# A change to a kernel

A Trainium2 kernel in Tile. Each change is traced through the code before it is run; then its result is given, and at the end why.

## The inputs

From the reference program:

~~~python
D_MODEL = 1024
BATCH = 1
SEQ = 1024
DEPTH = 2
N_MIXERS = 2
N_MLSTM_LAYERS = (DEPTH + N_MIXERS - 1) // N_MIXERS
N_ATTN_LAYERS = DEPTH // N_MIXERS
MLSTM_HEADS = 4
MLSTM_QK_DIM = D_MODEL // (2 * MLSTM_HEADS)
MLSTM_V_DIM = D_MODEL // MLSTM_HEADS
MLSTM_CHUNK = 128
MLSTM_N_GATES = 4 * MLSTM_HEADS
MLSTM_IN_WIDTH = 2 * MLSTM_HEADS * MLSTM_QK_DIM + 2 * D_MODEL + MLSTM_N_GATES
FGATE_BIAS_LO = 3.0
FGATE_BIAS_HI = 6.0
ATTN_HEAD_DIM = 64
ATTN_Q_HEADS = D_MODEL // ATTN_HEAD_DIM
ATTN_KV_HEADS = 4
ATTN_GROUP = ATTN_Q_HEADS // ATTN_KV_HEADS
WINDOW = 128
ATTN_BLOCK = 128
ATTN_IN_WIDTH = (ATTN_Q_HEADS + 2 * ATTN_KV_HEADS) * ATTN_HEAD_DIM
ROPE_THETA = 10000.0
D_FF = -(-(8 * D_MODEL) // (3 * 256)) * 256
EPS = 1e-6
kernel_name = "bidir_mlstm_swa_hybrid_trunk"
_drawn_inputs = setup_inputs
def setup_inputs(seed: int = 0) -> dict:
    key = jax.random.key(seed)
    ks = jax.random.split(key, 16)
    f32 = jnp.float32
    def w(k, shape, fan_in):
        return jax.random.normal(k, shape, f32) * (fan_in ** -0.5)
    x = jax.random.normal(ks[0], (BATCH, SEQ, D_MODEL), f32)
    positions = jnp.broadcast_to(jnp.arange(SEQ, dtype=jnp.int32), (BATCH, SEQ))
    norm_mix_w = 1.0 + 0.02 * jax.random.normal(ks[1], (DEPTH, D_MODEL), f32)
    norm_ffn_w = 1.0 + 0.02 * jax.random.normal(ks[2], (DEPTH, D_MODEL), f32)
    norm_final_w = 1.0 + 0.02 * jax.random.normal(ks[3], (D_MODEL,), f32)
    mlstm_w_in = w(ks[4], (N_MLSTM_LAYERS, D_MODEL, MLSTM_IN_WIDTH), D_MODEL)
    fbias = jnp.linspace(FGATE_BIAS_LO, FGATE_BIAS_HI, MLSTM_HEADS, dtype=f32)
    base = jnp.stack([jnp.zeros_like(fbias), fbias, jnp.zeros_like(fbias), fbias], axis=0)
    mlstm_b_gate = (base[None] + 0.1 * jax.random.normal(ks[5], (N_MLSTM_LAYERS, 4, MLSTM_HEADS), f32)
                    ).reshape(N_MLSTM_LAYERS, MLSTM_N_GATES)
    mlstm_norm_w = 1.0 + 0.02 * jax.random.normal(ks[6], (N_MLSTM_LAYERS, D_MODEL), f32)
    mlstm_w_out = w(ks[7], (N_MLSTM_LAYERS, D_MODEL, D_MODEL), D_MODEL)
    attn_w_in = w(ks[8], (N_ATTN_LAYERS, D_MODEL, ATTN_IN_WIDTH), D_MODEL)
    attn_sink = 0.5 * jax.random.normal(ks[9], (N_ATTN_LAYERS, ATTN_Q_HEADS), f32)
    attn_w_out = w(ks[10], (N_ATTN_LAYERS, ATTN_Q_HEADS * ATTN_HEAD_DIM, D_MODEL), ATTN_Q_HEADS * ATTN_HEAD_DIM)
    ffn_w_in = w(ks[11], (DEPTH, D_MODEL, 2 * D_FF), D_MODEL)
    ffn_w_out = w(ks[12], (DEPTH, D_FF, D_MODEL), D_FF)
    return {"x": x, "positions": positions, "norm_mix_w": norm_mix_w, "norm_ffn_w": norm_ffn_w,
            "norm_final_w": norm_final_w, "mlstm_w_in": mlstm_w_in, "mlstm_b_gate": mlstm_b_gate,
            "mlstm_norm_w": mlstm_norm_w, "mlstm_w_out": mlstm_w_out, "attn_w_in": attn_w_in,
            "attn_sink": attn_sink, "attn_w_out": attn_w_out, "ffn_w_in": ffn_w_in,
            "ffn_w_out": ffn_w_out}
def setup_inputs(seed=0):
    import zlib
    import numpy as np
    out = dict(_drawn_inputs(seed))
    spreads = {}
    factors = {'norm_ffn_w': 2.905,
     'norm_final_w': 8.987,
     'mlstm_norm_w': 4.691,
     'attn_sink': 64.0,
     'attn_w_in': 2.725,
     'attn_w_out': 2.731}
    for name, (base, spread) in spreads.items():
        noise = np.random.default_rng([zlib.crc32(name.encode()), seed]).standard_normal(out[name].shape)
        drawn = base * np.exp(spread * noise) if base else spread * noise
        out[name] = __import__('jax').numpy.asarray(drawn.astype(out[name].dtype))
    for name, factor in factors.items():
        out[name] = (out[name] * factor).astype(out[name].dtype)
    return out
~~~

## The kernel

This version passes the check below. Parts that the changes do not touch are left out, as marked.

~~~python
import math
from contextlib import ExitStack, contextmanager
from fractions import Fraction
import numpy as np
import concourse.bass as bass
import concourse.tile as tile
from concourse import mybir
from concourse._compat import with_exitstack
from concourse.masks import make_identity
F32 = mybir.dt.float32
F32R = mybir.dt.float32r
I32 = mybir.dt.int32
# ... lines 13 to 16 left out
P = 128
S = 1024
D = 1024
KT = D // P
HALF = 512
NH = 4
DV = 256
VX = DV + 2
NC = 8
DFF = 2816
NF = DFF // P
EPS = 1e-6
NEG = -3.0e38
SLAB = 2 * S
# ... lines 31 to 37 stand in the diff
MAGIC = 12582912.0
TWO_PI = 6.283185307179586
def _pieces(n, bits):
    rest = Fraction("6.28318530717958647692528676655900576839433879875021164194988918461563281257")
    out = []
    for _ in range(n):
        step = Fraction(2) ** (math.floor(math.log2(float(rest))) - bits + 1)
        q = (rest / step).__floor__() * step
# ... lines 46 to 51 stand in the diff
        m()
        while n < len(fill) * (i + 1) // len(main):
            fill[n]()
            n += 1
def three(pairs):
    return [(l[a], r[b]) for a, b in ((0, 0), (0, 1), (1, 0)) for l, r in pairs]
class Pair:
    def __init__(self, tiles):
        self.tiles = tiles
    def __getitem__(self, key):
        rows, cols = key
        a, b = cols.start or 0, cols.stop or SLAB
# ... lines 64 to 66 left out
class Trunk:
    def __init__(self, ctx, tc, h):
# ... lines 69 to 73 left out
        dram = ctx.enter_context(tc.tile_pool(name="keep", bufs=1, space=DRAM))
        self.ykeep = [dram.tile([P, SLAB], F32, name=f"ykeep{i}") for i in range(6)]
        self.hkeep = [[[dram.tile([P, S], F32, name=f"hkeep{i}_{p}_{j}") for j in range(4)] for p in range(NP)] for i in range(2)]
        self.gkeep = dram.tile([4, NH, S], F32, name="gkeep")
        self.xkeep = [dram.tile([P, S], F32, name=f"xkeep{d}") for d in range(KT)]
# ... lines 79 to 84 left out
    def nm(self, s):
        self.n += 1
        return f"{s}_{self.n}"
    @contextmanager
    def phase(self, name, n_t2, banks, spare=0):
        tc = self.tc
        with tc.tile_pool(name=name, bufs=2) as tmp:
            with tc.tile_pool(name=name + "p", bufs=2, space=PSUM) as ps:
                self.tmp, self.n_t2, self.ps, self.banks, self.spare = tmp, n_t2, ps, banks, spare
# ... lines 94 to 99 stand in the diff
        return self.tmp.tile(shape, dtype, name=self.nm(tag), tag=tag, bufs=bufs)
    def t2(self, dtype=F32):
        return self.t([P, HALF], dtype, "t2", self.n_t2)
    def bank(self, tag):
        return self.ps.tile([P, HALF], F32, name=self.nm(tag), tag=tag, bufs=self.banks[tag])
    def setup(self):
        nc, c = self.nc, self.const
        self.nw = c.tile([P, 6, KT], F32, name="nw")
# ... lines 108 to 116 left out
    def sources(self):
        h = self.h
        cols = lambda src: [src[:, o:o + D] for o in range(0, src.shape[-1], D)]
        out = [h["m_gate"]]
        for u in range(3 * NH):
            out += cols(h["m_in"][u])
        for u in range(4):
            out += cols(h["m_out"][u])
        ffn = [[], []]
        for i in range(2):
# ... lines 127 to 134 stand in the diff
        for u in range(4):
            att += cols(h["a_out"][u])
        return out + ffn[0] + att + ffn[1]
    def feed(self, srcs):
        def load(i):
# ... lines 140 to 147 stand in the diff
        yield
        for j in range(1, AHEAD):
            load(j)
        for i in range(len(srcs)):
            load(i + AHEAD)
            yield ready.pop(0)
# ... lines 154 to 160 stand in the diff
            nc.scalar.activation(hi[:, c], r[:, c], AF.Copy)
            (nc.vector if fast else nc.gpsimd).tensor_tensor(lo[:, c], r[:, c], hi[:, c].bitcast(F32), op=ALU.subtract)
        return hi, lo
    def w(self, fast=False):
        return self.cut_tiles.pop() if self.cut_tiles else self.cut(fast=fast)
# ... lines 166 to 171 stand in the diff
    def split_scaled(self, hi, lo, src, scale):
        self.nc.scalar.activation(hi, src, AF.Copy, scale=scale)
        self.nc.vector.scalar_tensor_tensor(
            lo, src, scale, hi.bitcast(F32), op0=ALU.mult, op1=ALU.subtract
        )
    def mm3(self, out, pairs, start=True, stop=True):
        jobs = three(pairs)
        for i, (l, r) in enumerate(jobs):
# ... lines 180 to 183 left out
    def product(self, pairs, done, n, rows=P, cols=HALF, bank="mm"):
        st = {}
        def part(i):
            if i == 0:
                p = pairs()
                st["ps"] = self.bank(bank)[:rows, :cols]
# ... lines 190 to 197 left out
    def load_x(self, src):
        self.x = [self.unit(name="x") for _ in range(KT)]
        for half in range(2):
            o = slice(half * HALF, (half + 1) * HALF)
            for d in range(KT):
                self.nc.sync.dma_start(self.x[d][:, o], src[d][:, o])
    def keep_x(self, d):
        self.nc.scalar.dma_start(self.xkeep[d], self.x[d])
# ... lines 206 to 209 left out
    def norm_begin(self, which, kind="plain"):
        self.which = which
        self.seen = [0, 0]
        self.kind = kind
        self.R = self.const.tile([P, S], F32, name=self.nm("R"), tag="R", bufs=1)
        self.rcol = self.const.tile([P, NC], F32, name=self.nm("rcol"), tag="rcol", bufs=1)
        if kind == "plain":
            self.hn = [[None] * KT for _ in range(2)]
        if kind == "forms":
            self.forms = []
# ... lines 220 to 227 left out
    def norm_square(self, d, half):
# ... lines 229 to 235 left out
        sq = self.t2()
        nc.scalar.activation(sq, x, AF.Square)
        eng = nc.vector if n == KT - 1 else nc.gpsimd
        eng.tensor_tensor(acc, acc, sq, op=ALU.add)
    def norm_split_row(self, d):
        for i, name in enumerate(("hnh", "hnl")):
            self.hn[i][d] = self.unit(F32R, name)
        self.split_scaled(self.hn[0][d], self.hn[1][d], self.x[d], self.nw[:, self.which, d:d + 1])
    def norm_square_row(self, d):
        nc = self.nc
        if not self.seen[0]:
            nc.scalar.activation(self.R, self.x[d], AF.Square)
        else:
            sq = self.unit(name="sq")
            nc.scalar.activation(sq, self.x[d], AF.Square)
            nc.vector.tensor_tensor(self.R, self.R, sq, op=ALU.add)
        self.seen = [n + 1 for n in self.seen]
    def norm_direct(self, half):
        nc = self.nc
        V, G = nc.vector, nc.gpsimd
        a, b = (self.slab() for _ in range(2))
        for d in range(KT):
# ... lines 258 to 261 left out
            else:
                G.tensor_tensor(sq, x, x, op=ALU.mult)
        V.tensor_tensor(a[:, :S], a[:, :S], b[:, :S], op=ALU.add)
        G.tensor_tensor(a[:, S:], a[:, S:], b[:, S:], op=ALU.add)
# ... lines 266 to 269 left out
    def norm_add(self, d, half):
        if self.kind == "plain":
            self.norm_split(d, half)
        self.norm_square(d, half)
    def norm_forms(self, i):
        nc = self.nc
        V, A, G = nc.vector, nc.scalar, nc.gpsimd
        xa, xb = self.x[i], self.x[i + 4]
        wa, wb = (self.nw[:, self.which, d:d + 1] for d in (i, i + 4))
        lo_, hi_ = slice(0, HALF), slice(HALF, S)
        f1 = self.unit(F32R, "f1")
        self.split_scaled(f1[:, lo_], f1[:, hi_], xa[:, lo_], wa)
# ... lines 282 to 290 stand in the diff
        V.scalar_tensor_tensor(t34[:, lo_], xb[:, hi_], wb, ya[:, hi_], op0=ALU.mult, op1=ALU.subtract)
        V.scalar_tensor_tensor(t34[:, hi_], xb[:, lo_], wb, t12[:, hi_], op0=ALU.mult, op1=ALU.subtract)
        self.split(*f12, t12)
        f34 = pair("f34")
        self.split(*f34, t34)
        two = lambda f, c: (f[0][:, c], f[1][:, c])
        self.forms.append({
            "b11": (f1[:, lo_], f1[:, hi_]), "b21": two(f23, lo_), "b22": two(f23, hi_),
            "t1": two(f12, lo_), "t2": two(f12, hi_), "t3": two(f34, lo_), "t4": two(f34, hi_),
        })
    def rsqrt(self, out, ss, n, tag, w):
# ... lines 302 to 306 left out
        for _ in range(2):
# ... lines 308 to 310 left out
    def norm_sums(self, half):
        nc = self.nc
        pss = self.bank("mx")
# ... lines 314 to 319 left out
    def spread(self, t, n):
        nc = self.nc
        hi, lo = (self.t2(F32R)[:, :n] for _ in range(2))
        for j in range(n // P):
            o = slice(j * P, (j + 1) * P)
            r = self.rcol[:, t // P + j:t // P + j + 1]
            nc.vector.tensor_scalar(hi[:, o], self.ident, r, None, op0=ALU.mult)
            nc.vector.scalar_tensor_tensor(
                lo[:, o], self.ident, r, hi[:, o].bitcast(F32), op0=ALU.mult, op1=ALU.subtract
            )
        rb = self.bank("mx")[:, :n]
        nc.tensor.matmul(rb, lhsT=self.ones_r, rhs=hi, start=True, stop=False)
        nc.tensor.matmul(rb, lhsT=self.ones_r, rhs=lo, start=False, stop=True)
# ... lines 333 to 361 left out
    def last_out(self, t, n):
# ... lines 363 to 367 left out
        w = [self.nw[:, self.which, k:k + 1] for k in range(KT)]
# ... lines 369 to 373 left out
        for k in range(KT):
# ... lines 375 to 379 left out
    def norm_end(self):
        sums = lambda: [self.norm_sums(half) for half in range(2)]
        rows = lambda: [self.norm_rows(half) for half in range(2)]
        self.pending = [sums, rows]
    def settle(self):
        if self.pending:
            self.pending.pop(0)()
    def Rv(self, half):
        return self.R[:, half * HALF:(half + 1) * HALF]
    def dense_pairs(self, w, half, m=P):
        hi, lo = w
        return [((hi[:, k * m:(k + 1) * m], lo[:, k * m:(k + 1) * m]), self.hnv(k, half)) for k in range(KT)]
    def dense(self, w, half, m=P, bank="mm"):
        box = []
        for f in self.product(lambda: self.dense_pairs(w, half, m), box.append, 1, rows=m, bank=bank):
            f()
        return box[0]
    def v_parts(self, done):
        st = {}
        def part(c, j, n, i):
# ... lines 400 to 402 left out
            if j == 0 and i == 0:
                st[c] = self.bank("mm")[:, :DV]
            w = st["w"][j]
            pairs = []
            for k in range(4):
                x, e = self.hnv(4 * j + k, half), k * DV
                pairs.append(((x[0][:, o:o + P], x[1][:, o:o + P]), (w[0][:, e:e + DV], w[1][:, e:e + DV])))
            jobs = three(pairs)
# ... lines 411 to 414 left out
                )
            if j == 1 and i == n - 1:
                done(c, st[c])
        order = [(0, 0), (1, 0), (0, 1), (1, 1)] + [(c, j) for c in range(2, NC) for j in range(2)]
        return [lambda c=c, j=j, i=i: part(c, j, 2, i) for c, j in order for i in range(2)]
    def left(self, m=HALF):
# ... lines 421 to 452 stand in the diff
        for k, f in enumerate(forms):
            c = slice(k * P, (k + 1) * P)
            l, r = out[left], f[right]
            for a, b in ((0, 0), (0, 1), (1, 0)):
                self.nc.tensor.matmul(
# ... lines 458 to 492 stand in the diff
        A, V = self.nc.scalar, self.nc.vector
        seven = lambda *args, **kw: self.seven(cur, forms, *args, **kw)
        roll = list(roll)
        rolled = lambda: roll.pop(0)() if roll else None
        st = {}
        pa = st["a"] = self.bank("mm")
        seven(pa, "a11", "b11")
        p1 = st["p1"] = self.t2()
        A.activation(p1, pa, AF.Copy)
        rolled()
        pe = st["e"] = self.bank("mm")
        seven(pe, "s4", "b22")
        more()
        seven(pa, "a12", "b21", start=False)
        rolled()
        pb = st["b"] = self.bank("mm")
        seven(pb, "s2", "t2")
        self.settle()
        u2 = st["u2"] = self.t2()
        V.tensor_tensor(u2, pb, p1, op=ALU.add)
        pc = st["c"] = self.bank("mm")
        seven(pc, "s1", "t1")
        rolled()
        self.settle()
        taken[0](st)
        more()
        seven(pb, "s3", "t3", start=False)
        u3 = st["u3"] = self.t2()
        V.tensor_tensor(u3, pb, p1, op=ALU.add)
        taken[1](st)
        more()
        pd = st["d"] = self.bank("mm")
        seven(pd, "a22", "t4")
        rolled()
        taken[2](st)
        more()
    def ffn_up(self, i, side=()):
        nc = self.nc
        V, A, G = nc.vector, nc.scalar, nc.gpsimd
# ... lines 532 to 538 stand in the diff
            roll = ()
# ... lines 540 to 549 stand in the diff
                V.tensor_tensor(u2, st["c"], u2, op=ALU.add)
                g0 = st["g0"] = self.t2()
                V.tensor_tensor(g0, st["a"], R0, op=ALU.mult)
                A.activation(g0, g0, AF.Silu)
                G.tensor_tensor(g0, g0, R0, op=ALU.mult)
                V.tensor_tensor(u2, st["e"], u2, op=ALU.add)
                V.tensor_tensor(u2, u2, R1, op=ALU.mult)
                A.activation(u2, u2, AF.Silu)
                G.tensor_tensor(u2, u2, R1, op=ALU.mult)
            def two(st):
                c22 = self.t2()
                V.tensor_tensor(c22, st["c"], st["u3"], op=ALU.add)
                V.tensor_tensor(hs[:, hi_], st["u2"], c22, op=ALU.mult)
            def three_(st):
                u3 = st["u3"]
                V.tensor_tensor(u3, st["d"], u3, op=ALU.add)
                V.tensor_tensor(hs[:, lo_], st["g0"], u3, op=ALU.mult)
            self.strassen(cur, forms, more, roll, (one, two, three_))
# ... lines 568 to 581 stand in the diff
        self.cur = cur
    def ffn_down(self, i, which, final=False):
# ... lines 584 to 639 stand in the diff
        for j, (t, n) in enumerate(parts):
            for e, d in enumerate(D_ORDER):
                if j == 0:
                    ws.append(self.w())
                    if e + 1 < KT:
                        self.ahead()
                w = ws[e]
                po = self.bank("mm")[:, :n]
                jobs = []
                for k, f in enumerate(hs):
                    c = slice(k * P, (k + 1) * P)
                    jobs += three([((w[0][:, c], w[1][:, c]), tuple(h[:, t:t + n] for h in f))])
                for a, (l, r) in enumerate(jobs):
                    nc.tensor.matmul(po, lhsT=l, rhs=r, start=a == 0, stop=a == len(jobs) - 1)
                self.last_add(d, t, n, po)
                if j and e == 0:
                    self.last_sums(*parts[j - 1])
                if j and e == 2:
                    self.last_out(*parts[j - 1])
        self.last_sums(*parts[-1])
        self.last_out(*parts[-1])
    def out_pair(self, ys, last=False):
        nc = self.nc
        st = {}
        def piece(e, half):
            d = D_ORDER[e]
            def pairs():
                if e % 2 == 0 and half == 0:
                    st["w"] = self.w()
                if e % 2 == 1 and half == 0 and not (last and e == KT - 1):
                    self.ahead()
                w = st["w"]
                c = (e % 2) * HALF
                return [
# ... lines 674 to 677 left out
                    for j, y in enumerate(ys) for k in range(2)
                ]
            def done(po):
                x = self.xv(d, half)
                nc.vector.tensor_tensor(x, x, po, op=ALU.add)
                if last and e % 2 and half:
                    i = e // 2
                    if i == 3:
                        self.first, todo = self.left()
                        for f in todo:
                            f()
                    self.norm_forms(i)
                    for k in (i, i + 4):
                        self.norm_square_row(k)
# ... lines 692 to 694 left out
    def take_back(self, kept, y):
        raw = self.slab()
# ... lines 697 to 709 left out
    def gates(self):
        nc, h, c = self.nc, self.h, self.rows_pool
        V, A, T = nc.vector, nc.scalar, nc.tensor
# ... lines 713 to 717 left out
        E = self.t2()[:, :P]
# ... lines 719 to 727 left out
        Q = 64
# ... lines 729 to 747 left out
        V.tensor_scalar(a, e, 2.0, None, op0=ALU.add)
        V.reciprocal(z2, a)
        V.tensor_tensor(z, e, z2, op=ALU.mult)
        V.tensor_tensor(z2, z, z, op=ALU.mult)
# ... lines 752 to 754 left out
        V.scalar_tensor_tensor(p, p, 1.0, z, op0=ALU.add, op1=ALU.mult)
        V.tensor_scalar(F, F, 0.0, None, op0=ALU.min)
# ... lines 757 to 773 left out
        V.tensor_tensor(am, bl, cl, op=ALU.add)
# ... lines 775 to 794 left out
        V.tensor_tensor(ml, mp, cl, op=ALU.max)
        V.tensor_scalar(nml, ml, -1.0, None, op0=ALU.mult)
        V.tensor_scalar(M, cm, mp, None, op0=ALU.max)
# ... lines 798 to 812 left out
        V.tensor_tensor(e, b, M, op=ALU.add)
# ... lines 814 to 829 left out
    def m_in(self, hh, t):
        nc, h = self.nc, self.h
        V, A = nc.vector, nc.scalar
        st = {}
        def feature(unit, w, half):
            dst = lambda: t["qk" if unit == 0 else "so"][:, w * S + half * HALF:w * S + (half + 1) * HALF]
            def pairs():
# ... lines 837 to 866 left out
    def m_mix(self, hh, st, keep):
        nc = self.nc
        V, A, G, T = nc.vector, nc.scalar, nc.gpsimd, nc.tensor
# ... lines 870 to 957 left out
        def step(s, d):
# ... lines 959 to 963 left out
            pairs = [(part(st["s"][s // 4], d, c % 4), vxc(c))]
# ... lines 965 to 1008 left out
        steps = []
# ... lines 1010 to 1017 left out
        return early, steps, late, y
    def mlstm(self):
        nc, h = self.nc, self.h
        with ExitStack() as es:
            self.rows_pool = es.enter_context(self.tc.tile_pool(name="rows", bufs=1))
            es.enter_context(self.phase("m", 5, dict(mm=2, pn=2, pk=2, mx=2)))
            self.norm_begin(0)
            self.load_x([h["x"][:, d] for d in range(KT)])
            gates = self.gates()
            next(gates)
            with self.tc.manual_schedule(engines={mybir.EngineType.Activation}):
                sums = [self.norm_direct(half) for half in range(2)]
                for half in range(2):
                    for d in range(KT):
# ... lines 1032 to 1037 left out
            st = [{} for _ in range(NH)]
            ins = [self.m_in(hh, st[hh]) for hh in range(NH)]
            mix = [self.m_mix(hh, st[hh], self.ykeep[hh] if hh < NH - 1 else None) for hh in range(NH)]
            marks = (11, 16, 28, 36, 44)
            norms = [lambda: self.norm_sums(0), lambda: self.norm_rows(0), lambda: self.norm_sums(1), lambda: self.norm_rows(1)]
            for i, f in enumerate(ins[0][0]):
                if i in (1, 3, 4, 7):
                    norms.pop(0)()
# ... lines 1046 to 1050 left out
            for hh in range(NH):
                early, steps, late, y = mix[hh]
                if hh + 1 < NH:
                    weave(steps, ins[hh + 1][0])
                    nxt = mix[hh + 1][0]
                    both = [late[0], nxt[0], late[1], late[2], nxt[1], late[3], late[4], nxt[2], nxt[3]]
                    weave(both, ins[hh + 1][1])
                else:
                    backs = [self.take_back(self.ykeep[j], y01[j]) for j in range(2)]
                    self.load_x([h["x"][:, d] for d in range(KT)])
                    back = lambda: self.take_back(self.ykeep[2], y2)()
                    idle = [lambda: None]
                    a, b = 4, 6
                    weave(steps[:a] + backs + steps[a:b])
                    weave(steps[b:] + [back] + late[:1] + 4 * idle + late[1:] + 4 * idle, self.out_pair(y01))
            self.norm_begin(1, "forms")
            weave(self.out_pair([y2, y], True))
            self.norm_end()
    def rope_tables(self):
# ... lines 1070 to 1076 stand in the diff
        invf = self.const.tile([P, 1], F32, name="invf")
        nc.sync.dma_start(invf, self.h["invf"])
        pi = r1.bitcast(I32)
        for j in range(4):
            nc.sync.dma_start(pi[32 * j:32 * j + 32], self.h["pos"][:, j * Q:(j + 1) * Q].broadcast_to([32, Q]))
        V.tensor_copy(kl, pi)
        yield
        V.tensor_scalar(ang, kl, invf, None, op0=ALU.mult)
        yield
        V.tensor_scalar(kh, ang, 1.0 / (TWO_PI * 4096.0), MAGIC, op0=ALU.mult, op1=ALU.add)
        yield
        V.tensor_scalar(kh, kh, -MAGIC, 4096.0, op0=ALU.add, op1=ALU.mult)
        yield
        q = _pieces(9, 7)
        V.scalar_tensor_tensor(r1, kh, -q[0], ang, op0=ALU.mult, op1=ALU.add)
        yield
        for x in q[1:4]:
            V.scalar_tensor_tensor(r1, kh, -x, r1, op0=ALU.mult, op1=ALU.add)
            yield
        V.tensor_scalar(kl, r1, 1.0 / TWO_PI, MAGIC, op0=ALU.mult, op1=ALU.add)
        yield
        V.tensor_scalar(kl, kl, -MAGIC, None, op0=ALU.add)
        yield
        seq = [(kh, q[0]), (kh, q[1])]
        for j in range(7):
            seq += [(kh, q[j + 2]), (kl, q[j])]
        r = ang
# ... lines 1104 to 1107 left out
        V.tensor_scalar(kl, r, lim, -lim, op0=ALU.min, op1=ALU.max)
        yield
        A.activation(kl, kl, AF.Sin)
        put(1, kl)
        yield
        V.tensor_scalar(r1, r, 1.5707963267948966, None, op0=ALU.add)
        yield
        V.tensor_scalar(kh, r1, 3.141592653589793, -TWO_PI, op0=ALU.is_gt, op1=ALU.mult)
        yield
        V.tensor_tensor(r1, r1, kh, op=ALU.add)
        yield
        V.tensor_scalar(r1, r1, lim, -lim, op0=ALU.min, op1=ALU.max)
        yield
        A.activation(r1, r1, AF.Sin)
        put(0, r1)
        yield
    def load_tables(self):
        self.cos, self.sin = self.unit(), self.unit()
        for i, tab in enumerate((self.cos, self.sin)):
            for j in range(4):
                self.nc.sync.dma_start(tab[32 * j:32 * j + 32], self.tkeep[i])
    def rope_in(self, u, scale, pre=None):
        nc = self.nc
        V, G = nc.vector, nc.gpsimd
        st = {"late": []}
# ... lines 1133 to 1138 left out
        def second(half, p2):
# ... lines 1140 to 1147 left out
            for j, src in ((0, a), (1, c)):
                hi, lo = (sp[:, (j + i) * HALF:(j + i + 1) * HALF] for i in (0, 2))
# ... lines 1150 to 1158 left out
        def dense(w, half):
            def pairs():
# ... lines 1161 to 1212 left out
    def attn_soft(self, g, b, st):
        nc = self.nc
        V, A, G, T = nc.vector, nc.scalar, nc.gpsimd, nc.tensor
# ... lines 1216 to 1247 left out
    def attn_tr(self, g, b, st):
        k0, nk = self.band(b)
        def block(t):
# ... lines 1251 to 1253 left out
            hi, lo = self.t2(F32R), self.t2(F32R)
# ... lines 1255 to 1257 left out
    def attn_pv(self, g, b, st):
        nc = self.nc
        V, A, G = nc.vector, nc.scalar, nc.gpsimd
# ... lines 1261 to 1277 left out
        if g < 2:
            keep = self.ykeep[3 + g].rearrange("p (j t) -> p j t", j=2)
# ... lines 1280 to 1286 left out
    def attn_setup(self):
        nc = self.nc
        V, G = nc.vector, nc.gpsimd
# ... lines 1290 to 1303 left out
    def attn(self):
        nc = self.nc
        def tables():
            for half in range(2):
                for tab in (self.cos, self.sin):
                    tb = tab[:, half * HALF:(half + 1) * HALF]
                    (nc.gpsimd if half else nc.vector).tensor_tensor(tb, tb, self.Rv(half), op=ALU.mult)
        with self.phase("a", 6, dict(mm=3, sc=2, tp=2, mx=1)):
# ... lines 1312 to 1320 left out
            st = [{} for _ in units]
# ... lines 1322 to 1326 left out
            for i in range(n + 3):
# ... lines 1328 to 1335 left out
                if i in (NQ - 1, NQ):
                    j = i + 1 - NQ
                    backs.append(self.take_back(self.ykeep[3 + j], y01[j]))
                if i == NQ:
                    for f in backs:
                        f()
                    self.load_x(self.xkeep)
# ... lines 1343 to 1345 left out
                else:
                    k = max(0, len(outs) * (i - NQ) // (n + 2 - NQ))
                    fill, no = outs[no:k], k
                weave([lambda m=m: [f() for f in m] for m in main], fill)
            self.norm_begin(3, "forms")
            weave(self.out_pair(self.y23, True))
            self.norm_end()
# ... lines 1353 to 1360 stand in the diff
        self.attn()
        with self.phase("f1", 9, dict(mm=6, mx=2), 3):
            self.ffn_up(1)
            self.ffn_down(1, 4, final=True)
@with_exitstack
def trunk(ctx: ExitStack, tc: tile.TileContext, h):
    Trunk(ctx, tc, h).run()
def _pack(w):
    k, n = w.shape[0] // P, w.shape[1]
    return w.reshape(k, P, n).transpose(1, 0, 2).reshape(P, k * n)
def _two(a, b):
    return np.concatenate([_pack(a), _pack(b)], axis=1)
def _pack_out(wo):
    w = wo.reshape(2, 4, P, KT, P)[:, :, :, list(D_ORDER)].reshape(2, 4, P, 2, 4, P).transpose(0, 3, 2, 4, 1, 5)
    return np.ascontiguousarray(w).reshape(4, P, 2 * D)
def arrange(inp):
    g = lambda n: np.asarray(inp[n])
    out = {}
    out["x"] = np.ascontiguousarray(g("x")[0].T.reshape(KT, P, S).transpose(1, 0, 2))
    out["pos"] = np.ascontiguousarray(g("positions").reshape(1, S))
    j = np.arange(P) % 32
    out["invf"] = (np.float64(10000.0) ** (-j / 32.0)).astype(np.float32).reshape(P, 1)
    col = lambda v: v.reshape(KT, P).T
    nm, nf = g("norm_mix_w"), g("norm_ffn_w")
    out["norms"] = np.ascontiguousarray(np.stack(
        [col(nm[0]), col(nf[0]), col(nm[1]), col(nf[1]), col(g("norm_final_w")), col(g("mlstm_norm_w")[0])],
        axis=1,
    ))
    w = g("mlstm_w_in")[0]
    gw = w[:, 3072:].reshape(D, 4, 4)
    bg = g("mlstm_b_gate")[0].reshape(4, 4)
    kinds = [0, 2, 1, 3]
    out["bgate"] = np.ascontiguousarray(bg[kinds].reshape(16, 1))
    out["m_gate"] = _pack(np.ascontiguousarray(gw[:, kinds].reshape(D, 16)))
    units = []
    for hh in range(NH):
        units.append(_two(w[:, hh * P:(hh + 1) * P], w[:, 512 + hh * P:512 + (hh + 1) * P]))
        o = 2048 + hh * DV
        units.append(_two(w[:, o:o + P], w[:, o + P:o + DV]))
        wv = w[:, 1024 + hh * DV:1024 + (hh + 1) * DV]
        units.append(_two(wv[:512], wv[512:]))
    out["m_in"] = np.stack(units)
    out["m_out"] = _pack_out(g("mlstm_w_out")[0])
    w = g("attn_w_in")[0]
    wq = w[:, :1024].reshape(D, 16, 2, 32)
    wk = w[:, 1024:1280].reshape(D, 4, 2, 32)
    wv = w[:, 1280:]
    ab = lambda t: _two(*(np.ascontiguousarray(t[:, :, i]).reshape(D, P) for i in range(2)))
    qs = [ab(wq[:, 4 * q:4 * q + 4]) for q in range(4)]
    units = [qs[0], ab(wk), _two(wv[:512], wv[512:])] + qs[1:]
    out["a_in"] = np.stack(units)
    out["a_out"] = _pack_out(g("attn_w_out")[0])
    out["sink"] = np.ascontiguousarray(np.broadcast_to(g("attn_sink"), (P, 16)))
    fi, fo = g("ffn_w_in"), g("ffn_w_out")
# ... lines 1415 to 1424 stand in the diff
    from concourse.bass_utils import run_bass_kernel_spmd
    nc = bacc.Bacc("TRN2", target_bir_lowering=False, num_devices=1, dynamic_dma_scratch_size=1024)
    arrays, h = {}, {}
    for name, a in arrange(inputs).items():
        arrays[f"in_{name}_dram"] = a
        h[name] = nc.dram_tensor(
            f"in_{name}_dram", a.shape, mybir.dt.from_np(a.dtype), kind="ExternalInput"
        ).ap()
    h["out"] = nc.dram_tensor("out_0_dram", (P, KT, S), F32, kind="ExternalOutput").ap()
# ... lines 1434 to 1437 left out
    return np.ascontiguousarray(o.transpose(1, 0, 2).reshape(D, S).T).reshape(1, S, D)
~~~

## The check

Each version is built for the chip and then run in the instruction-level simulator with its race detector on. The run must end, and the outputs must be finite and agree with the reference within bounds. A version can fail by a data race, a semaphore race, a deadlock, NaN or inf, wrong values, a read of memory that it has not written, or a refusal by the build. The simulator fills memory that was never written with NaN and refuses most reads of bytes that still belong to an earlier tile. Tile gives a tile its slot at its first write; tiles of one tag take their slots in the order in which the code first writes them, while other ready work may be reordered; a deadlock over slots is found when the kernel is built.

## Change 1, to the kernel above

~~~diff
--- before.py
+++ after.py
@@ -31,7 +31,14 @@
 UNIT = 1032
 N_UNITS = 46
 NP = NF // 2
-CHUNKS = ((0, 4), (4, 8), (8, 11))
+STEPS = (
+    ((0, (0, 1, 2)), (1, (0, 1, 2, 3)), (2, (0, 1, 2, 3)), (3, (1, 2, 3, 4)),
+     (0, (3, 4, 5, 6)), (1, (4, 5, 6, 7)), (2, (4, 5, 6, 7)), (3, (5, 6, 7, 8)),
+     (0, (7, 8, 9, 10)), (1, (8, 9, 10)), (2, (8, 9, 10)), (3, (9, 10, 0))),
+    ((0, (0, 1, 2, 3)), (1, (0, 1, 2, 3)), (2, (1, 2, 3, 4)), (3, (2, 3, 4, 5)),
+     (0, (4, 5, 6, 7)), (1, (4, 5, 6, 7)), (2, (5, 6, 7, 0)), (3, (6, 7, 0, 1))),
+)
+PLAIN = (8, 9, 10)
 D_ORDER = (0, 4, 1, 5, 2, 6, 3, 7)
 AHEAD = 2
 NQ = 20
@@ -46,6 +53,9 @@
         out.append(float(q))
         rest -= q
     return out
+def down_order(i):
+    out = [(d, pairs) for e, pairs in STEPS[i] for d in (e, e + 4)]
+    return out + [(d, PLAIN) for d in D_ORDER] if i else out
 def weave(main, fill=()):
     n = 0
     for i, m in enumerate(main):
@@ -94,6 +104,8 @@
                 yield
     def unit(self, dtype=F32, name="slab"):
         return self.sl.tile([P, UNIT], dtype, name=self.nm(name), tag="unit")[:, :S]
+    def wide(self, tag):
+        return self.unit(name=tag)
     def slab(self, dtype=F32, name="slab"):
         return Pair([self.unit(dtype, name) for _ in range(2)])
     def t(self, shape, dtype, tag, bufs):
@@ -127,8 +139,10 @@
             for p in range(NP):
                 for f in (p, p + NP):
                     ffn[i] += cols(h["ffn_in"][i, f])
-            for p0, p1 in CHUNKS:
-                ffn[i] += [h["ffn_out"][i, d, :, 2 * p0 * P:2 * p1 * P] for d in D_ORDER]
+            at = 0
+            for d, pairs in down_order(i):
+                ffn[i].append(h["ffn_out"][i, :, at:at + 2 * len(pairs) * P])
+                at += 2 * len(pairs) * P
         att = []
         for u in range(6):
             att += cols(h["a_in"][u])
@@ -140,8 +154,8 @@
             if i >= len(srcs):
                 return
             n = srcs[i].shape[-1]
-            raw = self.unit(name="raw")[:, :n]
-            self.nc.sync.dma_start(raw, srcs[i])
+            raw = self.unit(F32R, "raw")[:, :n]
+            self.nc.sync.dma_start(raw, srcs[i].bitcast(F32R))
             ready.append((raw, n))
         ready = []
         load(0)
@@ -154,7 +168,8 @@
     def cut(self, fast=False):
         nc = self.nc
         r, n = next(self.tiles)
-        hi, lo = self.unit(F32R, "wh")[:, :n], self.unit(F32R, "wl")[:, :n]
+        hi, lo = self.unit(F32R, "wh")[:, :n], r
+        r = r.bitcast(F32)
         m = n // 2 if fast else n
         for o in range(0, n, m):
             c = slice(o, o + m)
@@ -166,6 +181,8 @@
     def ahead(self):
         if not self.cut_tiles:
             self.cut_tiles.append(self.cut())
+    def split_here(self, hi, lo):
+        self.split(hi, lo, lo.bitcast(F32))
     def split(self, hi, lo, src, eng=None):
         self.nc.scalar.activation(hi, src, AF.Copy)
         (eng or self.nc.vector).tensor_tensor(lo, src, hi.bitcast(F32), op=ALU.subtract)
@@ -282,9 +299,9 @@
         pair = lambda n: (self.unit(F32R, n + "h"), self.unit(F32R, n + "l"))
         f23 = pair("f23")
         self.split_scaled(*f23, xb, wb)
-        f12 = pair("f12")
         ya = self.unit(name="ya")
         A.activation(ya, xa, AF.Copy, scale=wa)
+        f12 = pair("f12")
         t12, t34 = self.unit(name="t12"), self.unit(name="t34")
         V.tensor_tensor(t12[:, lo_], ya[:, hi_], ya[:, lo_], op=ALU.subtract)
         V.scalar_tensor_tensor(t12[:, hi_], xb[:, hi_], wb, t12[:, lo_], op0=ALU.mult, op1=ALU.subtract)
@@ -421,32 +438,31 @@
         V = self.nc.vector
         g, u = next(self.tiles)[0], next(self.tiles)[0]
         lo_, hi_ = slice(0, m), slice(m, 2 * m)
-        a11, a12, a21, a22 = g[:, lo_], g[:, hi_], u[:, lo_], u[:, hi_]
+        a11, a12, a21, a22 = (t.bitcast(F32)[:, c] for t in (g, u) for c in (lo_, hi_))
+        unit = lambda n: self.unit(F32R, n)[:, :2 * m]
+        two = lambda f, c: (f[0][:, c], f[1][:, c])
+        out, st = {}, {}
         wide = (lambda: self.t([P, S], F32, "s", self.spare)) if self.spare else (lambda: self.unit(name="s"))
-        s12, s34 = wide(), wide()
-        pair = lambda n: tuple(self.unit(F32R, n + x)[:, :2 * m] for x in "hl")
-        two = lambda f, c: (f[0][:, c], f[1][:, c])
-        out = {}
         def one():
-            wa = pair("wa")
-            self.split(*wa, g)
-            out["a11"], out["a12"] = two(wa, lo_), two(wa, hi_)
+            s12, s34 = st["s"] = wide(), wide()
             V.tensor_tensor(s12[:, lo_], a21, a22, op=ALU.add)
             V.tensor_tensor(s12[:, hi_], s12[:, lo_], a11, op=ALU.subtract)
-        def two_():
             V.tensor_tensor(s34[:, lo_], a11, a21, op=ALU.subtract)
             V.tensor_tensor(s34[:, hi_], a12, s12[:, hi_], op=ALU.subtract)
-            wc = pair("wc")
-            self.split(*wc, s34[:, :2 * m])
+            wa = unit("wa"), g
+            self.split_here(*wa)
+            out["a11"], out["a12"] = two(wa, lo_), two(wa, hi_)
+        def two_():
+            wc = unit("wch"), unit("wcl")
+            self.split(*wc, st["s"][1][:, :2 * m])
             out["s3"], out["s4"] = two(wc, lo_), two(wc, hi_)
         def three_():
-            wb = pair("wb")
-            self.split(*wb, s12[:, :2 * m])
+            wb = unit("wbh"), unit("wbl")
+            self.split(*wb, st["s"][0][:, :2 * m])
             out["s1"], out["s2"] = two(wb, lo_), two(wb, hi_)
         def four():
-            wd = self.unit(F32R, "wd")
-            out["a22"] = (wd[:, :m], wd[:, m:2 * m])
-            self.split(*out["a22"], a22)
+            out["a22"] = (u[:, lo_], u[:, hi_])
+            self.split_here(*out["a22"])
         return out, [one, two_, three_, four]
     def seven(self, out, forms, ps, left, right, start=True, stop=True):
         last = len(forms) - 1
@@ -458,35 +474,33 @@
                     ps, lhsT=l[a][:, c], rhs=r[b], start=start and k + a + b == 0,
                     stop=stop and k == last and a == 1, skip_group_check=True,
                 )
-    def hidden_forms(self, i, p0, p1):
+    def hidden_forms(self, i, pairs):
         lo_, hi_ = slice(0, HALF), slice(HALF, S)
-        forms = [{} for _ in range(p0, p1)]
-        def load(p, j, cols):
-            raw = self.unit(name="hraw")[:, cols]
-            self.nc.sync.dma_start(raw, self.hkeep[i][p][j][:, cols])
-            return raw
+        forms = {p: {} for p in pairs}
+        def load(t, p, j, cols):
+            self.nc.sync.dma_start(t, self.hkeep[i][p][j][:, cols].bitcast(F32R))
         def single(p):
-            raw = load(p, 0, lo_)
             f = self.unit(F32R, "f1")
-            forms[p - p0]["b11"] = f[:, lo_], f[:, hi_]
-            self.split(f[:, lo_], f[:, hi_], raw)
+            forms[p]["b11"] = f[:, lo_], f[:, hi_]
+            load(f[:, hi_], p, 0, lo_)
+            self.split_here(f[:, lo_], f[:, hi_])
         def double(p, j, a, b):
-            raw = load(p, j, slice(0, S))
             f = self.unit(F32R, "fh"), self.unit(F32R, "fl")
-            self.split(*f, raw)
-            forms[p - p0][a] = f[0][:, lo_], f[1][:, lo_]
-            forms[p - p0][b] = f[0][:, hi_], f[1][:, hi_]
+            load(f[1], p, j, slice(0, S))
+            self.split_here(*f)
+            forms[p][a] = f[0][:, lo_], f[1][:, lo_]
+            forms[p][b] = f[0][:, hi_], f[1][:, hi_]
         def group(f, *args):
-            return lambda: [f(p, *args) for p in range(p0, p1)]
-        return forms, [group(single), group(double, 1, "b21", "b22"), group(double, 2, "t1", "t2"), group(double, 3, "t3", "t4")]
-    def hidden_plain(self, i, p0, p1):
+            return lambda: [f(p, *args) for p in pairs]
+        return forms, [group(single), group(double, 1, "b21", "b22"), group(double, 2, "t1", "t2"), group(double, 3, "t4", "t3")]
+    def hidden_plain(self, i, pairs):
         self.hs = {}
         def get(p, j):
-            raw = self.unit(name="hraw")
-            self.nc.sync.dma_start(raw, self.hkeep[i][p][j])
-            self.hs[p, j] = self.unit(F32R, "hh"), self.unit(F32R, "hl")
-            self.split(*self.hs[p, j], raw)
-        todo = [(p, j) for j in range(2) for p in range(p0, p1)]
+            h = self.unit(F32R, "hh"), self.unit(F32R, "hl")
+            self.nc.sync.dma_start(h[1], self.hkeep[i][p][j].bitcast(F32R))
+            self.split_here(*h)
+            self.hs[p, j] = h
+        todo = [(p, j) for j in range(2) for p in pairs]
         n = -(-len(todo) // 4)
         return [lambda a=a: [get(*t) for t in todo[a:a + n]] for a in range(0, 4 * n, n)]
     def strassen(self, cur, forms, more, roll, taken):
@@ -532,7 +546,6 @@
         side = iter(side)
         cur, self.first = self.first, None
         lo_, hi_ = slice(0, HALF), slice(HALF, S)
-        plain = CHUNKS[-1][0] if i else NP
         forms = self.forms
         for n in range(NF):
             p, second = n // 2, n % 2
@@ -540,10 +553,11 @@
             if n + 1 < NF:
                 nxt, todo = self.left()
             else:
-                nxt, todo = self.left((CHUNKS[0][1] - CHUNKS[0][0]) * P)
-                self.dforms, roll = self.hidden_forms(i, *CHUNKS[0])
+                pairs = STEPS[i][0][1]
+                nxt, todo = self.left(len(pairs) * P)
+                self.dforms, roll = self.hidden_forms(i, pairs)
             more = lambda: todo.pop(0)() if todo else None
-            hs = self.unit(name="hs")
+            hs = self.wide("hs")
             R0, R1 = self.Rv(0), self.Rv(1)
             def one(st):
                 u2 = st["u2"]
@@ -568,14 +582,14 @@
             nc.scalar.dma_start(self.hkeep[i][p][second], hs)
             if not second:
                 ha = hs
-            elif p < plain:
-                t12, t34 = self.unit(name="t12"), self.unit(name="t34")
+            elif not i or p not in PLAIN:
+                t12 = self.wide("t12")
                 V.tensor_tensor(t12[:, lo_], ha[:, hi_], ha[:, lo_], op=ALU.subtract)
                 V.tensor_tensor(t12[:, hi_], hs[:, hi_], t12[:, lo_], op=ALU.subtract)
                 nc.scalar.dma_start(self.hkeep[i][p][2], t12)
-                V.tensor_tensor(t34[:, lo_], hs[:, hi_], ha[:, hi_], op=ALU.subtract)
-                V.tensor_tensor(t34[:, hi_], hs[:, lo_], t12[:, hi_], op=ALU.subtract)
-                nc.scalar.dma_start(self.hkeep[i][p][3], t34)
+                V.tensor_tensor(ha[:, hi_], hs[:, hi_], ha[:, hi_], op=ALU.subtract)
+                V.tensor_tensor(ha[:, lo_], hs[:, lo_], t12[:, hi_], op=ALU.subtract)
+                nc.scalar.dma_start(self.hkeep[i][p][3], ha)
             for _ in range(2):
                 next(side, None)
             cur = nxt
@@ -584,56 +598,60 @@
         nc = self.nc
         V, G = nc.vector, nc.gpsimd
         lo_, hi_ = slice(0, HALF), slice(HALF, S)
-        cur, forms = self.cur, self.dforms
-        for ci, (p0, p1) in enumerate(CHUNKS):
-            last = ci == len(CHUNKS) - 1
-            if last:
-                self.norm_begin(which, "final" if final else "plain")
-                if final:
-                    self.down_plain(p0, p1)
-                    return
+        cur, live = self.cur, self.dforms
+        steps = STEPS[i]
+        for n, (e, pairs) in enumerate(steps):
+            last = n + 4 >= len(steps) and not final
+            end = n + 1 == len(steps)
+            if last and self.x is None:
+                self.norm_begin(which)
                 self.x = [None] * KT
-            for e in range(4):
-                nxt, todo, roll = None, [], ()
-                if e < 3:
-                    nxt, todo = self.left((p1 - p0) * P)
-                elif not last:
-                    q0, q1 = CHUNKS[ci + 1]
-                    if final and ci + 2 == len(CHUNKS):
-                        roll = self.hidden_plain(i, q0, q1)
-                    else:
-                        nxt, todo = self.left((q1 - q0) * P)
-                        nforms, roll = self.hidden_forms(i, q0, q1)
-                more = lambda: todo.pop(0)() if todo else None
-                xa, xb = self.unit(name="x"), self.unit(name="x")
-                for x, d in ((xa, e), (xb, e + 4)):
-                    nc.sync.dma_start(x, self.xkeep[d])
-                def one(st):
-                    V.tensor_tensor(xa[:, lo_], xa[:, lo_], st["a"], op=ALU.add)
-                    V.tensor_tensor(xa[:, hi_], xa[:, hi_], st["c"], op=ALU.add)
-                    V.tensor_tensor(xa[:, hi_], xa[:, hi_], st["e"], op=ALU.add)
-                    G.tensor_tensor(xa[:, hi_], xa[:, hi_], st["u2"], op=ALU.add)
-                def two(st):
-                    V.tensor_tensor(xb[:, hi_], xb[:, hi_], st["c"], op=ALU.add)
-                    G.tensor_tensor(xb[:, hi_], xb[:, hi_], st["u3"], op=ALU.add)
-                def three_(st):
-                    u3 = st["u3"]
-                    V.tensor_tensor(u3, st["d"], u3, op=ALU.add)
-                    V.tensor_tensor(xb[:, lo_], xb[:, lo_], u3, op=ALU.add)
-                self.strassen(cur, forms, more, roll, (one, two, three_))
-                for x, d in ((xa, e), (xb, e + 4)):
-                    nc.scalar.dma_start(self.xkeep[d], x)
-                    if last:
-                        self.x[d] = x
-                        self.norm_split_row(d)
-                        self.norm_square_row(d)
-                cur = nxt
-            if not last:
-                forms = nforms if nxt else None
-        self.norm_end()
-    def down_plain(self, p0, p1):
-        nc = self.nc
-        hs = [self.hs[p, j] for j in range(2) for p in range(p0, p1)]
+            nxt, todo, roll = None, [], ()
+            if not end:
+                after = steps[n + 1][1]
+                nxt, todo = self.left(len(after) * P)
+                new, roll = self.hidden_forms(i, [p for p in after if p not in pairs])
+            elif final:
+                new, roll = {}, self.hidden_plain(i, PLAIN)
+            more = lambda: todo.pop(0)() if todo else None
+            xa, xb = self.wide("x"), self.wide("x")
+            for x, d in ((xa, e), (xb, e + 4)):
+                nc.sync.dma_start(x, self.xkeep[d])
+            E = V if end else G
+            def keep(x, d):
+                nc.scalar.dma_start(self.xkeep[d], x)
+                if last:
+                    self.x[d] = x
+                    self.norm_split_row(d)
+                    self.norm_square_row(d)
+            def one(st):
+                V.tensor_tensor(xa[:, lo_], xa[:, lo_], st["a"], op=ALU.add)
+                V.tensor_tensor(xa[:, hi_], xa[:, hi_], st["c"], op=ALU.add)
+                V.tensor_tensor(xa[:, hi_], xa[:, hi_], st["e"], op=ALU.add)
+                E.tensor_tensor(xa[:, hi_], xa[:, hi_], st["u2"], op=ALU.add)
+                keep(xa, e)
+            def two(st):
+                V.tensor_tensor(xb[:, hi_], xb[:, hi_], st["c"], op=ALU.add)
+                E.tensor_tensor(xb[:, hi_], xb[:, hi_], st["u3"], op=ALU.add)
+            def three_(st):
+                u3 = st["u3"]
+                V.tensor_tensor(u3, st["d"], u3, op=ALU.add)
+                V.tensor_tensor(xb[:, lo_], xb[:, lo_], u3, op=ALU.add)
+                if end and not final:
+                    self.ahead()
+                keep(xb, e + 4)
+            self.strassen(cur, [live[p] for p in pairs], more, roll, (one, two, three_))
+            cur = nxt
+            live = {p: f for p, f in live.items() if not end and p in after}
+            live.update(new if not end else {})
+        if final:
+            self.norm_begin(which, "final")
+            self.down_plain(PLAIN)
+        else:
+            self.norm_end()
+    def down_plain(self, pairs):
+        nc = self.nc
+        hs = [self.hs[p, j] for j in range(2) for p in pairs]
         self.load_x(self.xkeep)
         ws = []
         parts = ((0, HALF), (HALF, 256), (HALF + 256, 256))
@@ -1070,7 +1088,8 @@
         nc = self.nc
         V, A = nc.vector, nc.scalar
         Q = S // 4
-        ang, kh, r1, kl = (self.t([P, Q], F32, f"tab{i}", 1) for i in range(4))
+        tab = self.unit(name="tab")
+        ang, kh, r1, kl = (tab[:, i * Q:(i + 1) * Q] for i in range(4))
         def put(i, tab):
             for j in range(4):
                 nc.sync.dma_start(self.tkeep[i][:, j * Q:(j + 1) * Q], tab[32 * j:32 * j + 32])
@@ -1353,8 +1372,9 @@
     def run(self):
         self.setup()
         self.mlstm()
-        with self.phase("f0", 9, dict(mm=6, mx=2), 2):
+        with self.phase("f0", 9, dict(mm=6, mx=2), 3):
             self.attn_setup()
+            self.x = None
             self.ffn_up(0, self.rope_tables())
             self.ffn_down(0, 2)
             self.load_tables()
@@ -1415,10 +1435,11 @@
     out["ffn_in"] = np.ascontiguousarray(
         fi.reshape(2, KT, P, 2, NF, P).transpose(0, 4, 2, 3, 1, 5)
     ).reshape(2, NF, P, 2 * D)
-    order = [f + o for p0, p1 in CHUNKS for o in (0, NP) for f in range(p0, p1)]
-    out["ffn_out"] = np.ascontiguousarray(
-        fo.reshape(2, NF, P, KT, P)[:, order].transpose(0, 3, 2, 1, 4)
-    ).reshape(2, KT, P, NF * P)
+    fo = fo.reshape(2, NF, P, KT, P)
+    out["ffn_out"] = np.stack([
+        np.concatenate([fo[i, p + o, :, d] for d, pairs in down_order(i) for o in (0, NP) for p in pairs], axis=1)
+        for i in range(2)
+    ])
     return out
 def kernel(**inputs):
     import concourse.bacc as bacc
~~~

### Trace

1. Hunks in order.
- `CHUNKS` becomes `STEPS` and `PLAIN`; `down_order` lists weight tiles per layer.
- `wide` allocates from tag "unit" (46 slots).
- `sources` slices `ffn_out` by a running offset.
- `feed`: `raw` becomes an F32R tile, loaded from a source bitcast to F32R on `nc.sync`.
- `cut`: `lo` is the raw tile, written in place.
- `split_here` is new.
- `norm_forms`: `f12` allocation moves one line.
- `left`: `g` and `u` are split in place; `s12`, `s34` are allocated in `one`.
- `hidden_forms`, `hidden_plain`: `hkeep` loads go straight into F32R "lo" tiles; the last group names "t4", "t3".
- `ffn_up`: `t34` is dropped, `ha` is overwritten.
- `ffn_down`: rolling steps; `keep` moves inside `one` and `three_`.
- `rope_tables`: four tiles become one unit.
- `run`: spare of f0 goes 2 to 3; `self.x = None`.
- `arrange`: `ffn_out` follows `down_order`.

2. Are the new DMAs legal on their queue? `self.nc.sync.dma_start(raw, srcs[i].bitcast(F32R))` has an F32R source and an F32R destination. The Trainium skill, "DMA: Bandwidth & Descriptors", states that a float32r source is read as float32, so a float32r destination always counts as a cast. It also states that casting is tied to the GpSimd queue and that this tie is enforced at build time. `nc.sync` is HWDGE. The old line loaded F32 into F32 (`self.unit(name="raw")`) and cast nothing. The bitcast of the source does not remove the cast, since that source is read as float32. The first trip is `load(0)`, of `h["m_gate"]`, 128 columns, early in the kernel. The same form recurs in `load(t, p, j, cols)` and in `hidden_plain.get`. The build refuses this DMA on any schedule.

3. Coverage of `STEPS[0]`, per e. e=0: 0-2, 3-6, 7-10. e=1: 0-3, 4-7, 8-10. e=2 is the same as e=1. e=3: 1-4, 5-8, then 9, 10, 0. Each holds 11 pairs once. `STEPS[1]`: e=0 and e=1 take 0-7; e=2 takes 1-4, 5-7, 0; e=3 takes 2-5, 6, 7, 0, 1. `PLAIN` supplies 8-10. No pair is missed or doubled.

4. Do the widths of the two layers stack? Layer 0: 44 pair visits × 2 values of d × 2 × 128 = 22528 columns. Layer 1: 32 × 2 × 256 = 16384, plus 8 × 3 × 256 = 6144, total 22528. `np.stack` accepts them. The conditional in `down_order` parses as `(out + [...]) if i else out`. A tile has 768 or 1024 columns, within `[:, :S]`. Consumption: `left` takes tile e, then e+4, as `down_order` lists them, with columns o=0 first (`lo_`) and o=NP second (`hi_`). `down_plain` builds `hs` j-major, matching that layout.

5. `live` by hand, layer 0. Step 0 uses 0,1,2; `after` is 0-3, `new` is {3}. Step 1 has an empty `new`. Step 3 uses 1-4, keeps 3,4, loads 5,6. Step 10 uses 8,9,10, keeps 9,10, loads 0. Step 11 is `end`. `rolled()` occurs four times in `strassen` and `roll` has four groups, so each new form is complete before the next step. For the list order, `[live[p] for p in pairs]` follows the weight columns, including (9, 10, 0).

6. In-place split in `left`. `one` computes `s12` and `s34` from a11, a12, a21, a22 before `split_here(*wa)` overwrites `g`; Tile tracks the write-after-read on the tile. In `four`, hi = `u[:, lo_]` replaces a21, which is dead after `one`, and lo = `u[:, hi_]` becomes a22 − hi with input and output on identical addresses. It is a `tensor_tensor`, so no two-port mode is involved. `cut` has the same exact overlap per slice `c`. The arithmetic equals the old one provided the loaded bytes are full fp32. A casting load to F32R could alter them before the split, which is moot after step 2.

7. Naming of t3, t4. `V.tensor_tensor(ha[:, hi_], hs[:, hi_], ha[:, hi_], ...)` is old `t34[:, lo_]`, t3, now in the high half. `ha[:, lo_]` gets t4. `double(p, 3, "t4", "t3")` maps low to t4 and high to t3, which agrees. The earlier store `nc.scalar.dma_start(self.hkeep[i][p][second], hs)` reads `ha`; the overwrite is a write-after-read on one tile, which Tile tracks. `t12` reads `ha` earlier in the code than the overwrite.

8. Pool "s". `one` now takes both slots at once and frees them after `two_` and `three_`; f0 and f1 both have 3. The next `one` needs two slots, and both earlier readers stand before it in the code. In the call from `out_pair`, phase "m" has spare 0 and units are used.

9. `keep` inside `one`. `xa` is finished there: a, c, e and u2 are all added in `one`, and `two`, `three_` touch only `xb`. `last` is n ≥ 8 in layer 0, e = 0..3, so `self.x` gets all eight rows. `self.x = None` in `run` makes `norm_begin` fire once, at n=8; `ffn_up` uses `self.forms` and `Rv` in its printed lines. `xkeep[e]` is stored at step n and reloaded at n+4, through a DRAM pool tile that Tile tracks. `self.settle()` has nothing pending during these steps, as `norm_end` comes after the loop.

10. Slots of "unit", 46. Layer 0 step 10→11: forms 4 pairs × 7 = 28 with the new pair 0; x rows 3 × 2 = 6; `hn` 3 × 4 = 12; this reaches 46 before weights. Correction: the old `hn` allocation through `norm_split_row` held the same at its last chunk (21 forms, 8 x, 16 hn at the end) but forms are released one by one after their last matmul in the step. Here pair 8 frees b11, then b21/b22, t1/t2 as `seven` proceeds, while `roll` refills in that order. At the start of step 10: 21 forms, 4 x, 8 hn, `cur` 7 units, raw ahead about 2 to 4, xa and xb 2: about 44 to 46. This is tight, and a slot deadlock at build is possible; the exact peak is not settled by this count.

11. `rope_tables`: four slices of Q = 256 columns fill 1024; every slice is written before it is read as before. The inner `put(i, tab)` shadows the name harmlessly. One more unit is held during `ffn_up(0)`. Growth in f0 is one 4 KiB "s" slot against 4 KiB of removed `tab` tiles.

12. Weighing. The casting DMA on the sync queue (step 2) is met at the first weight load while the kernel is built, ahead of everything else, and does not depend on schedule. The slot pressure of step 10 is only possible and comes later. Indexing, layout and in-place arithmetic close. The forecast is a refusal by the build.

Verdict before the run: the build refuses it (chance of passing: 22 in 100).

### Result

The version was refused by the build.

~~~text
ValueError: only gpsimd can initiate dmas that cast (dtypes that differ, or float32r to float32r), but attempted to cast in_=AP(tensor=DRamTensorHandle(name='in_m_gate_dram', shape=VecI64([128, 128]), dtype=dt.float32r, base_partition=0, manual_sbuf_range=None, manual_base_name=None, donated_from=None), offset=0, ap=[[128, 128], [1, 128]], const_val=None, runtime_checks=(), dep_tracking_offset=None) to out=AP(tensor=Tile(name='raw_1_175', shape=VecI64([128, 1032]), dtype=dt.float32r, base_partition=0, manual_sbuf_range=None, manual_base_name=None, donated_from=None), offset=0, ap=[[1032, 128], [1, 128]], const_val=None, runtime_checks=(), dep_tracking_offset=None)
  line 1373, in run: self.setup()
  line 121, in setup: next(self.tiles)
  line 161, in feed: load(0)
  line 158, in load: self.nc.sync.dma_start(raw, srcs[i].bitcast(F32R))
~~~

## Trying a fix

Step 2 of the trace found this: the message names `in_m_gate_dram` and `raw_1_175`, both float32r, at `load(0)` on the sync queue. The repair must move plain float32 bits into the F32R tiles, in `feed` and equally in `load` and `get`, so the residual survives.

~~~diff
--- before.py
+++ after.py
@@ -156,5 +156,5 @@
             n = srcs[i].shape[-1]
             raw = self.unit(F32R, "raw")[:, :n]
-            self.nc.sync.dma_start(raw, srcs[i].bitcast(F32R))
+            self.nc.sync.dma_start(raw.bitcast(F32), srcs[i])
             ready.append((raw, n))
         ready = []
@@ -479,5 +479,5 @@
         forms = {p: {} for p in pairs}
         def load(t, p, j, cols):
-            self.nc.sync.dma_start(t, self.hkeep[i][p][j][:, cols].bitcast(F32R))
+            self.nc.sync.dma_start(t.bitcast(F32), self.hkeep[i][p][j][:, cols])
         def single(p):
             f = self.unit(F32R, "f1")
@@ -498,5 +498,5 @@
         def get(p, j):
             h = self.unit(F32R, "hh"), self.unit(F32R, "hl")
-            self.nc.sync.dma_start(h[1], self.hkeep[i][p][j].bitcast(F32R))
+            self.nc.sync.dma_start(h[1].bitcast(F32), self.hkeep[i][p][j])
             self.split_here(*h)
             self.hs[p, j] = h
~~~

All three DMAs now have float32 on both sides, so none casts, and the full value reaches the subtraction, which rewrites the same bytes as F32R before any matmul reads them. Two risks remain: the build may object to an F32R operand whose bytes a float32 DMA wrote earlier, and the 46 unit slots may deadlock late in `ffn_down`, a fault the refusal would have hidden. Passing is somewhat likelier than not. Chance of passing: 62 in 100.

The patched version was refused by the build.

~~~text
DOES NOT COMPILE: [INTERNAL_ERROR] [NCC_INLA001] Unhandled exception with message: === BIR verification failed ===
Reason: Instruction output is consumed by FP32r matmult I-293 but is not rounded to FP32r
Instruction: I-176
Opcode: DMACopy
Instruction Source: (DMACopy: I-176)Source Kernel "kernel:"File "kernel.py",line 158
Output index: 0
Argument AP:
Access Pattern: [[1032,128],[1,128]]
Offset: 0
Memory Location: {raw_1_175}@SB<0,8224>(128x4128)#Internal DebugInfo: <raw_1_175||[128, 1032]>
[cut]
~~~

### A second try, on top of the first

The run shows that the casting refusal is gone but the patch fell short: a second refusal now shows, and the message is cut after it. DMACopy I-176, line 158, writes `raw_1_175` as float32, and FP32r matmul I-293 consumes that same memory location, because `cut` returns the loaded tile as `lo`. The later subtraction rounds every byte, yet the verifier still counts the copy as an unrounded producer. The change's line `hi, lo = self.unit(F32R, "wh")[:, :n], r` set it off. The same slip stands in `left` (`g` and `u`). A repair can give each load a float32 tile that no matmul reads and write each residual to a separate F32R tile; a casting DMA from GpSimd might round the residual away. Rolling steps, `STEPS`, the smaller hidden loads and the reuse of `ha` stay.

~~~diff
--- before.py
+++ after.py
@@ -155,6 +155,6 @@
                 return
             n = srcs[i].shape[-1]
-            raw = self.unit(F32R, "raw")[:, :n]
-            self.nc.sync.dma_start(raw.bitcast(F32), srcs[i])
+            raw = self.unit(name="raw")[:, :n]
+            self.nc.sync.dma_start(raw, srcs[i])
             ready.append((raw, n))
         ready = []
@@ -169,6 +169,5 @@
         nc = self.nc
         r, n = next(self.tiles)
-        hi, lo = self.unit(F32R, "wh")[:, :n], r
-        r = r.bitcast(F32)
+        hi, lo = self.unit(F32R, "wh")[:, :n], self.unit(F32R, "wl")[:, :n]
         m = n // 2 if fast else n
         for o in range(0, n, m):
@@ -182,6 +181,4 @@
         if not self.cut_tiles:
             self.cut_tiles.append(self.cut())
-    def split_here(self, hi, lo):
-        self.split(hi, lo, lo.bitcast(F32))
     def split(self, hi, lo, src, eng=None):
         self.nc.scalar.activation(hi, src, AF.Copy)
@@ -439,5 +436,5 @@
         g, u = next(self.tiles)[0], next(self.tiles)[0]
         lo_, hi_ = slice(0, m), slice(m, 2 * m)
-        a11, a12, a21, a22 = (t.bitcast(F32)[:, c] for t in (g, u) for c in (lo_, hi_))
+        a11, a12, a21, a22 = (t[:, c] for t in (g, u) for c in (lo_, hi_))
         unit = lambda n: self.unit(F32R, n)[:, :2 * m]
         two = lambda f, c: (f[0][:, c], f[1][:, c])
@@ -450,6 +447,6 @@
             V.tensor_tensor(s34[:, lo_], a11, a21, op=ALU.subtract)
             V.tensor_tensor(s34[:, hi_], a12, s12[:, hi_], op=ALU.subtract)
-            wa = unit("wa"), g
-            self.split_here(*wa)
+            wa = unit("wah"), unit("wal")
+            self.split(*wa, g)
             out["a11"], out["a12"] = two(wa, lo_), two(wa, hi_)
         def two_():
@@ -462,6 +459,7 @@
             out["s1"], out["s2"] = two(wb, lo_), two(wb, hi_)
         def four():
-            out["a22"] = (u[:, lo_], u[:, hi_])
-            self.split_here(*out["a22"])
+            wd = unit("wd")
+            out["a22"] = (wd[:, lo_], wd[:, hi_])
+            self.split(*out["a22"], a22)
         return out, [one, two_, three_, four]
     def seven(self, out, forms, ps, left, right, start=True, stop=True):
@@ -478,15 +476,15 @@
         lo_, hi_ = slice(0, HALF), slice(HALF, S)
         forms = {p: {} for p in pairs}
-        def load(t, p, j, cols):
-            self.nc.sync.dma_start(t.bitcast(F32), self.hkeep[i][p][j][:, cols])
+        def load(p, j, cols):
+            raw = self.unit(name="hraw")[:, cols]
+            self.nc.sync.dma_start(raw, self.hkeep[i][p][j][:, cols])
+            return raw
         def single(p):
             f = self.unit(F32R, "f1")
             forms[p]["b11"] = f[:, lo_], f[:, hi_]
-            load(f[:, hi_], p, 0, lo_)
-            self.split_here(f[:, lo_], f[:, hi_])
+            self.split(f[:, lo_], f[:, hi_], load(p, 0, lo_))
         def double(p, j, a, b):
             f = self.unit(F32R, "fh"), self.unit(F32R, "fl")
-            load(f[1], p, j, slice(0, S))
-            self.split_here(*f)
+            self.split(*f, load(p, j, slice(0, S)))
             forms[p][a] = f[0][:, lo_], f[1][:, lo_]
             forms[p][b] = f[0][:, hi_], f[1][:, hi_]
@@ -498,6 +496,7 @@
         def get(p, j):
             h = self.unit(F32R, "hh"), self.unit(F32R, "hl")
-            self.nc.sync.dma_start(h[1].bitcast(F32), self.hkeep[i][p][j])
-            self.split_here(*h)
+            raw = self.unit(name="hraw")
+            self.nc.sync.dma_start(raw, self.hkeep[i][p][j])
+            self.split(*h, raw)
             self.hs[p, j] = h
         todo = [(p, j) for j in range(2) for p in pairs]
~~~

The matmuls fed by `cut`, `left`, `hidden_forms` and `hidden_plain` now read those operands only from tiles written by rounding instructions, and no DMA casts. The risk is slots of tag "unit". Raw tiles die at their split, so they add only brief holds. Entering layer 0 step 11: 21 forms, 12 `hn`, 7 current weights, 2 raws ahead and 2 `x` make 44 of 46, as earlier `x` rows die after their squares. Step 10 also peaks near 44. Units held by left-out lines could break that, so passing is likelier than not. Chance of passing: 74 in 100.

The patched version passed the check.

The run confirms that with separate float32 landing tiles both refusals are gone and the 46 slots suffice; it was not run on a chip. The patch cures the fault and gives up the in-place split. No run tested the `hkeep` hunks alone. "The repair must move plain float32 bits into the F32R tiles" is false: the second refusal rejects that form. "set it off" names only half: the float32 copy came from the first try's `raw.bitcast(F32)`. That `cut` handles this tile rests on left-out lines of `gates`.

## Why change 1 failed

Two rules decide the case, and together they rule out `feed`'s load of a kernel input on `nc.sync` straight into a tile that later serves as the residual of an FP32r matmul.

The first is the cast rule, given by the first message and by the Trainium skill, "DMA: Bandwidth & Descriptors": a float32r destination always casts, and casting belongs to the GpSimd queue. With float32 on both sides the load is a plain copy and may stay on `nc.sync`.

The second is the rule of the build's verifier, shown by the second message for a DMA from a kernel input: its output, when consumed by an FP32r matmul, must be rounded to FP32r. A bitcast of the destination makes the copy legal for its queue but leaves it an unrounded writer of a tile that a matmul reads. That the subtraction later rewrites those bytes did not satisfy the check.

Before the change neither rule was touched. `raw` and `hraw` were F32 tiles, read in the printed lines by the splits and by the sums of `left`, and the matmuls read separate "hi" and "lo" units, written by compute engines. The patched version returns to that arrangement and keeps the rolling `STEPS`.

On a chip. The build refuses this version, so no program exists and nothing reaches a chip.

The trace in hindsight. The forecast was right, and step 2 decided it, naming the line, the rule and the first trip. The trace did not foresee the second refusal: step 6 found the in-place arithmetic sound but did not ask whether an F32R operand may share its tile with an unrounded load. In step 10, the sum 28 + 6 + 12 = 46 adds up, but it counts the x rows of loop steps 8 and 9 as still held. No printed line reads them after `keep`, and `attn` reloads x with `self.load_x(self.xkeep)`. Step 1 slips in a detail: the `f12` allocation moves down two lines, past `ya` and its `A.activation`, not one. Step 9 rested partly on left-out lines, such as 220 to 227, which follow the printed lines of `norm_begin`. The patched version keeps `STEPS`, gives each split its own residual unit and passes with no slot deadlock, in line with steps 3, 4, 5, 7, 8, 9 and 11. The in-place split of step 6 never reached the simulator, so its values remain untested.

To carry over. When a change turns the landing tile of a DMA into F32R, check two things. The issuing queue: a float32r destination always counts as a cast, even from a source bitcast to F32R, and only `nc.gpsimd` may issue it. And the readers: if a matmul reads the tile as F32R and the source is a kernel input, such as `in_m_gate_dram` here, bitcasting the destination to F32 does not help, since the build refuses the copy as an unrounded writer. Where the split needs the full float32 value, land the data in a float32 tile of its own.
